# A change to a kernel

A Trainium2 kernel in Tile. Each change is traced through the code before it is run; then its result is given, and at the end why.

## The inputs

From the reference program:

~~~python
D_MODEL = 1024
BATCH = 1
SEQ = 1024
DEPTH = 1
N_META = 16
SB_HEADS = 8
SB_HEAD_DIM = 64
SB_WIDTH = SB_HEADS * SB_HEAD_DIM
SB_BLOCK = 128
GDN_HEADS = 4
GDN_HEAD_DIM = 128
GDN_WIDTH = GDN_HEADS * GDN_HEAD_DIM
GDN_CHUNK = 64
CONV_WIDTH = 4
MIX_WIDTH = SB_WIDTH + GDN_WIDTH
IN_WIDTH = 3 * SB_WIDTH + 4 * GDN_WIDTH + 2 * GDN_HEADS
N_GROUPS = 4
EXPERTS_PER_GROUP = 8
N_EXPERTS = N_GROUPS * EXPERTS_PER_GROUP
TOP_K = 2
D_EXPERT = 256
LN_EPS = 1e-5
RMS_EPS = 1e-6
DEEPNORM_ALPHA = float((2 * DEPTH) ** 0.25)
DEEPNORM_BETA = float((8 * DEPTH) ** -0.25)
kernel_name = "hymba_stickbreak_gdn_hmoe_deepnorm"
_first_inputs = setup_inputs
_narrow_inputs = setup_inputs
~~~

The reference program's inputs, by name, type and shape:

~~~text
x: float32 [1, 1024, 1024]
meta_tokens: float32 [16, 1024]
ln_in_g: float32 [1024]
ln_in_b: float32 [1024]
w_in: float32 [1, 1024, 3592]
conv_w: float32 [1, 4, 1536]
a_log: float32 [1, 4]
dt_bias: float32 [1, 4]
sb_norm_g: float32 [1, 64]
gdn_norm_g: float32 [1, 128]
w_out: float32 [1, 1024, 1024]
ln1_g: float32 [1, 1024]
ln1_b: float32 [1, 1024]
w_group: float32 [1, 1024, 4]
b_group: float32 [1, 4]
w_expert: float32 [1, 1024, 32]
b_expert: float32 [1, 32]
w1: float32 [1, 32, 1024, 256]
w3: float32 [1, 32, 1024, 256]
w2: float32 [1, 32, 256, 1024]
ln2_g: float32 [1, 1024]
ln2_b: float32 [1, 1024]
~~~

## The kernel

This version passes the check below. Parts that the changes do not touch are left out, as marked.

~~~python
from contextlib import ExitStack
import concourse.bass as bass
import concourse.tile as tile
from concourse import mybir
from concourse._compat import with_exitstack
from concourse.masks import make_identity
F32 = mybir.dt.float32
F32R = mybir.dt.float32r
I32 = mybir.dt.int32
AF = mybir.ActivationFunctionType
ALU = mybir.AluOpType
AX = mybir.AxisListType.X
PSUM = bass.MemoryType.PSUM
DRAM = bass.MemoryType.DRAM
P = 128
D = 1024
KT = 8
SEQ = 1024
NT = 8
NM = 16
L = SEQ + NM
HA = 8
DH = 64
HG = 4
NE = 32
# ... lines 26 to 32 stand in the diff
RBF, VBF = 2, 2
# ... lines 34 to 56 stand in the diff
RT = 2
GB = 3 * HA * DH
LN_EPS = 1e-5
RMS_EPS = 1e-6
# ... lines 61 to 67 stand in the diff
ALPHA = float(2.0 ** 0.25)
SCALE = DH ** -0.5
CH = [(0, 348), (348, 346), (694, 346)]
def span(t):
    return (NM, 0) if t == NT else (P, NM + t * P)
class Trunk:
    def __init__(self, ctx, tc, a, out, dump):
        self.ctx, self.tc, self.nc, self.a, self.out, self.dump = ctx, tc, tc.nc, a, out, dump
    def pool(self, name, side, **kw):
        return self.tc.tile_pool(name=name, bufs=1, side=side, reuse_waits="tile", **kw)
    def psum(self, name):
        return self.tc.tile_pool(name=name, bufs=1, space=PSUM, reuse_waits="tile")
    def bcast(self, ap1d, n):
        return bass.AP(tensor=ap1d.tensor, offset=ap1d.offset, ap=[[0, P], [1, n]])
    def split(self, src, hi, lo, eng=None):
        self.nc.scalar.activation(hi, src, AF.Copy)
        (eng or self.nc.vector).tensor_tensor(lo, src, hi.bitcast(F32), op=ALU.subtract)
    def rsqrt_into(self, o, ss, scale, eps):
        n, p = ss.shape[-1], ss.shape[0]
        self.nc.vector.tensor_scalar(o, ss, float(scale), float(eps), op0=ALU.mult, op1=ALU.add)
        self.nc.gpsimd.tensor_tensor(o, o, self.mhalf[:p, :1].to_broadcast([p, n]), op=ALU.pow)
    def ln_stats(self, src, p, eps=LN_EPS, raw=False):
        nc, small = self.nc, self.small
        st = small.tile([P, 2, 6], F32, name="lnst")
        for c in range(2):
            nc.vector.bn_stats(st[:p, c], src[:p, c * 512:(c + 1) * 512])
        mv = small.tile([P, 2], F32, name="lnmv")
        nc.vector.bn_aggr(mv[:p], st[:p].rearrange("p a b -> p (a b)"))
        rs = small.tile([P, 2], F32, name="lnrs")
        self.rsqrt_into(rs[:p, 0:1], mv[:p, 1:2], 1.0, eps)
        if raw:
            return mv, rs
        nc.vector.scalar_tensor_tensor(rs[:p, 1:2], mv[:p, 0:1], -1.0, rs[:p, 0:1],
                                       op0=ALU.mult, op1=ALU.mult)
        return rs
    def ln_apply(self, src, p, rs, xn):
        return self.nc.scalar.activation(xn[:p], src[:p], AF.Identity, bias=rs[:p, 1:2], scale=rs[:p, 0:1])
    def consts(self):
        nc, ctx, tc = self.nc, self.ctx, self.tc
        cst = ctx.enter_context(tc.tile_pool(name="cst", bufs=1))
        self.dram = dram = ctx.enter_context(tc.tile_pool(name="dram", bufs=1, space=DRAM))
        self.small = ctx.enter_context(tc.tile_pool(name="small", bufs=3))
        self.ident = cst.tile([P, P], F32, name="ident")
        make_identity(nc, self.ident)
# ... lines 112 to 117 left out
        self.hscr = dram.tile([SEQ, D], F32, name="hscr")
        self.zgd = dram.tile([SEQ, 512], F32, name="zgd")
        self.kqvd = dram.tile([P, 3 * HG, L], F32, name="kqvd")
        self.qkd = dram.tile([HA, 2, P, L], F32, name="qkd")
# ... lines 122 to 128 stand in the diff
        self.tri = vp.tile([P, P], F32, name="tri")
        nc.gpsimd.affine_select(out=self.tri, in_=self.ones, pattern=[[1, P]], compare_op=ALU.is_ge,
                                fill=0.0, base=0, channel_multiplier=-1)
        self.ba = vp.tile([P, NT + 1, 2 * HG], F32, name="ba")
        nc.gpsimd.memset(self.ba[:, NT, :], 0.0)
        self.rows = {n: vp.tile([P, NT + 1, HG], F32, name=n) for n in
                     ("beta", "g", "gc", "gl", "egc", "ege", "egl", "rk", "rq", "ca", "c1", "c2", "s1", "s2",
                      "t1", "t2", "egn")}
    def route_tiles(self):
        hp = self.ctx.enter_context(self.pool("res", "left"))
        self.gate = hp.tile([P, NT, 2], F32, name="gate")
        self.pose = hp.tile([P, NT, 2], F32, name="pose")
        self.oh = hp.tile([P, NT, 2, NE], F32, name="oh")
        self.val = hp.tile([P, NT], F32, name="val")
# ... lines 143 to 150 left out
    def proj_tok(self, wh, wl, n, t, o, w0=0):
# ... lines 152 to 154 left out
        for kt in range(KT):
# ... lines 156 to 160 left out
    def proj_feat(self, w, c, o):
        nc = self.nc
        wh, wl = w
        c0, n = CH[c]
        for kt in range(KT):
# ... lines 166 to 168 left out
    def load_w(self, wp, src, n, tag, bufs):
        raw = wp.tile([P, KT, n], F32, name=tag + "r", bufs=bufs)
        self.nc.sync.dma_start(raw, src)
        return raw
    def split_w(self, wp, raw, n, tag, bufs):
        wh = wp.tile([P, KT, n], F32R, name=tag + "h", bufs=bufs)
        wl = wp.tile([P, KT, n], F32R, name=tag + "l", bufs=bufs)
# ... lines 176 to 179 left out
    def phase1(self):
# ... lines 181 to 184 left out
        hp = es.enter_context(self.pool("hT", "right"))
# ... lines 186 to 188 left out
        ps = es.enter_context(self.psum("ps1"))
# ... lines 190 to 234 left out
                    tp = ps.tile([P, 4, P], F32, name="tp", bufs=4)
# ... lines 236 to 269 left out
                    tp = ps.tile([P, 4, P], F32, name="tp", bufs=4).rearrange("p a b -> p (a b)")
                    nc.tensor.matmul(tp, self.ones[:1, :], dst[:1, cs], start=True, stop=True)
                    nc.scalar.activation(dst[:, cs], tp, AF.Copy)
            wvs = [[wp.tile([P, KT, 256], F32R, name=f"wv{x}", bufs=2) for x in "hl"] for _ in range(2)]
# ... lines 274 to 343 left out
        al = self.small.tile([P, 2 * HG], F32, name="al", bufs=1)
# ... lines 345 to 357 left out
            pg = ps.tile([P, 4, P], F32, name="tp", bufs=4)
# ... lines 359 to 380 left out
        v, s1, s2 = [r[n][:, :NT] for n in ("rq", "s1", "s2")]
# ... lines 382 to 384 left out
        nc.gpsimd.tensor_tensor(s2, s1, s1, op=ALU.mult)
    def phase1b(self, es, ps):
        nc, tc, a, r, small = self.nc, self.tc, self.a, self.rows, self.small
# ... lines 388 to 390 left out
        raws, ws = {}, {}
# ... lines 392 to 435 left out
        bp, gp = [None], [None]
# ... lines 437 to 450 left out
        pg = ps.tile([P, 4, P], F32, name="tp", bufs=4)
# ... lines 452 to 454 left out
            tk = ps.tile([P, 4, P], F32, name="tp", bufs=4)
            sq = pool.tile([P, P], F32, name="sq", bufs=1)
# ... lines 457 to 466 left out
            pb = ps.tile([P, 4, P], F32, name="tp", bufs=4)
# ... lines 468 to 484 left out
            pk = ps.tile([P, 4, P], F32, name="tp", bufs=4)
            for h in range(HG):
                nc.tensor.matmul(pk[:p, h, :p], kt[:, h, :p], kt[:, h, :p], start=True, stop=True)
            A = bp[0].tile([P, HG, P], F32, name="A", bufs=2)
# ... lines 489 to 495 left out
        def gl(t):
            _, off = span(t)
            kq = ks[t] = gp[0].tile([P, 2 * HG, P], F32, name="kq", bufs=2)
            nc.sync.dma_start(kq, self.kqvd[:, :2 * HG, off:off + P])
        def gbuild(t):
            kq = ks.pop(t)
            pq = ps.tile([P, 4, P], F32, name="tp", bufs=4)
            for h in range(HG):
                nc.tensor.matmul(pq[:, h], kq[:, h], kq[:, HG + h], start=True, stop=True)
            G = gp[0].tile([P, HG, P], F32, name="G", bufs=2)
# ... lines 506 to 511 left out
        bs, fs, gs = ExitStack(), ExitStack(), ExitStack()
# ... lines 513 to 520 left out
        qk, solve, invert, meta = self.qk_stage(ps, ws, prep_load, prep_split, qp)
        def chain():
# ... lines 523 to 557 left out
            yield from invert()
        inv = chain()
        step = [0]
        conv = {s: i for s, (k, i) in enumerate(jobs) if k == "g"}
        for s, (k, i) in enumerate(jobs + [("", 0)] * 2):
            for c, _ in enumerate(cv0(s, i) if k == "g" else qk(s, i) if k == "q" else range(3)):
                step[0] = s
                if s > HG:
                    for _ in range(CA if s <= 2 * HG else CB):
                        next(inv, None)
                if c == 0:
                    if s - 1 in conv:
                        cv1(conv[s - 1])
                        cv2(conv[s - 1])
# ... lines 572 to 578 stand in the diff
    def qk_stage(self, ps, ws, prep_load, prep_split, qp):
        nc, r = self.nc, self.rows
        B = 32
        def qk(i, h):
            hi = qp.tile([P, L], F32R, name="qhi", bufs=1)
            lo = qp.tile([P, L], F32R, name="qlo", bufs=1)
            for c, (c0, n) in enumerate(CH):
                o = ps.tile([P, 512], F32, name="pj", bufs=3)
                self.proj_feat(ws[i], c, o)
                self.split(o[:, :n], hi[:, c0:c0 + n], lo[:, c0:c0 + n])
# ... lines 589 to 592 left out
            eng = nc.scalar if h in QSC else nc.sync
            eng.dma_start(self.qkd[h, 0], hi.bitcast(F32))
            eng.dma_start(self.qkd[h, 1], lo.bitcast(F32))
        def subst(sp, src, p, n, xdst, xtdst):
# ... lines 597 to 604 left out
            for j in range(n - 1):
                m = n - 1 - j
                tv = tmp[:p, :m, :j + 1]
# ... lines 608 to 619 left out
        def levels(lp, w):
# ... lines 621 to 623 left out
            A = lp.tile([P, 8, P], F32, name="Al", bufs=2)
# ... lines 625 to 634 left out
            pp = ps.tile([P, 8, 64], F32, name="tp", bufs=4)
# ... lines 636 to 647 left out
            pz = ps.tile([P, 8, 64], F32, name="tp", bufs=4)
# ... lines 649 to 659 left out
            pp = ps.tile([P, 8, 64], F32, name="tp", bufs=4)
# ... lines 661 to 665 left out
            pz = ps.tile([P, 8, 64], F32, name="tp", bufs=4)
# ... lines 667 to 685 left out
        def uw(lp, t, Z):
            p, _ = span(t)
            kv = kvs.pop(t)
            o = lp.tile([P, 3 * HG, P], F32, name="kuw", bufs=2)
            tk = ps.tile([P, 4, P], F32, name="tp", bufs=4)
            for h in range(HG):
                nc.tensor.transpose(tk[:p, h], kv[:, h, :p], self.ident)
            tv = ps.tile([P, 4, P], F32, name="tp", bufs=4)
# ... lines 694 to 706 left out
                pw = ps.tile([P, 4, P], F32, name="tp", bufs=4)
# ... lines 708 to 710 left out
            pu = ps.tile([P, 4, P], F32, name="tp", bufs=4)
# ... lines 712 to 717 left out
        def invert():
            with self.pool("lev", "right") as lp:
# ... lines 720 to 723 left out
                yield from uw(lp, NT, Zm)
                for w in range(NT // 2):
                    for Z in levels(lp, w):
                        yield
                    for t in (2 * w, 2 * w + 1):
                        if t + 1 < NT:
                            kv_load(lp, t + 1)
                        yield from uw(lp, t, Z[:, t % 2 * HG:(t % 2 + 1) * HG])
        def meta(sp):
            def ld(ab):
# ... lines 734 to 752 stand in the diff
        es, zs, gs_, os_, hs_ = [ExitStack() for _ in range(5)]
        ps = zs.enter_context(self.psum("ps2"))
        ZC, TBC = [Z1], [TB]
        ap = es.enter_context(self.pool("att", "left"))
        self.wos = ExitStack()
        wp = self.wp = self.wos.enter_context(self.pool("wo", "right"))
        wo = {}
        for k in (4, 6):
            w = [wp.tile([P, 4, 512], F32R, name=f"wo{k}{x}") for x in "hl"]
            for i in range(4):
                wo[k + i // 2, i % 2] = [v[:, i] for v in w]
        for s in range(2):
            for k in range(4):
                wo[k, s] = [wp.tile([P, 512], F32R, name="w13" + x, bufs=8) for x in "hl"]
        hp = hs_.enter_context(self.pool("half", "right"))
        gp = gs_.enter_context(self.pool("gdn", "right"))
# ... lines 769 to 781 stand in the diff
            mm = ap.tile([P, WU], F32, name="mm", bufs=MB)
            be = ap.tile([P, WU], F32, name="be", bufs=BB)
            for c0 in range((N - 1) // zc * zc, -1, -zc):
                c1 = min(N, c0 + zc)
# ... lines 786 to 792 stand in the diff
                            for k, st_ in ((kh, True), (kl, False)):
                                nc.tensor.matmul(z[:, s0 - c0:s1 - c0], q, k[:, s0 - b0:s1 - b0],
                                                 start=st_, stop=not st_)
                nc.scalar.activation(mm[:, c0:c1], z[:, :c1 - c0], AF.Sigmoid, scale=-SCALE)
                nc.scalar.activation(be[:, c0:c1], z[:, :c1 - c0], AF.Sigmoid, scale=SCALE)
            for v, fill in ((mm, 1.0), (be, 0.0)):
                for e in (N, ns[0]):
                    nc.gpsimd.affine_select(out=v[:, e - P:e], in_=v[:, e - P:e], pattern=[[-1, P]],
                                            compare_op=ALU.is_gt, fill=fill, base=0, channel_multiplier=1)
            st[h, u] = (mm, be)
        def at_b(h, u):
            mm, be = st[h, u]
# ... lines 805 to 813 left out
        def at_c(h, u):
            mm, be = st.pop((h, u))
            ns = widths(u)
            bl_ = blocks(u)
            wts_ = []
            for g0_ in range(0, len(bl_), 8):
                wt = ap.tile([P, 8, P], F32, name="wt", bufs=WB)
                for g in range(g0_, min(g0_ + 8, len(bl_)), 4):
                    bs = bl_[g:g + 4]
                    tp = ps.tile([P, 4, P], F32, name="tp", bufs=TBC[0])
                    for j, (kb, i) in enumerate(bs):
                        c = ns[0] * i + NM + kb * P
                        nc.tensor.transpose(tp[:, j], be[:, c:c + P], self.ident)
                    nc.scalar.activation(wt[:, g - g0_:g - g0_ + len(bs)], tp[:, :len(bs)], AF.Copy)
                wts_ += [wt[:, j] for j in range(8)]
            tp = ps.tile([P, 4, P], F32, name="tp", bufs=TBC[0])
            for i in range(2):
                nc.tensor.transpose(tp[:NM, i], be[:, ns[0] * i:ns[0] * i + NM], self.ident)
            wm = ap.tile([NM, 2, P], F32, name="wm", bufs=1)
# ... lines 833 to 839 stand in the diff
            hs = slice(h * DH, (h + 1) * DH)
            wt, wm = st.pop((h, u, "w"))
            for i in range(2):
                nc.tensor.matmul(op[i * DH:(i + 1) * DH], vm[:, hs], wm[:, i], start=True, stop=False)
# ... lines 844 to 877 stand in the diff
            nc.sync.dma_start(raw, a["w_out"][:, WK[i // 4] + i // 2 % 2, c:c + 512])
            return raw
        def wo_split(i, raw):
            self.split(raw, *wo[WK[i // 4] + i // 2 % 2, i % 2])
        ch, SS = {}, [None]
        def col(ap2, p):
            return ap2[:p, :, None].to_broadcast([p, HG, P])
        def tg():
            return ps.tile([P, 4, P], F32, name="tg", bufs=TG)
        def g_load(t):
            p, off = span(t)
            c = ch[t] = {}
            c["kuw"] = k = gp.tile([P, 3 * HG, P], F32, name="kuw", bufs=KB)
            ks = slice(HG if t == NT - 1 else 0, (2 if t == NT else 3) * HG)
            nc.sync.dma_start(k[:p, ks], self.kud[:p, t, ks])
            c["ke"], c["u"], c["w"] = [k[:, i * HG:(i + 1) * HG] for i in range(3)]
            if t == NT:
                return
            c["q"] = gp.tile([P, HG, P], F32, name="q", bufs=2)
# ... lines 897 to 903 stand in the diff
            if t == NT:
                c["v"] = c["u"]
                return
# ... lines 907 to 909 left out
            c["v"] = gp.tile([P, HG, P], F32, name="v", bufs=2)
            nc.vector.tensor_tensor(c["v"], pv, c["u"], op=ALU.add)
# ... lines 912 to 936 left out
                nc.tensor.matmul(po[:, h], c["G"][:, h], c["v"][:, h], start=True, stop=True)
            nc.vector.tensor_tensor(c["o"], po, c["o"], op=ALU.add)
        def g4(t):
# ... lines 940 to 943 left out
            sq = gp.tile([P, HG, P], F32, name="mg", bufs=1)
# ... lines 945 to 947 left out
            nc.vector.tensor_tensor(f, f, r["s2"][:, t], op=ALU.mult)
            self.rsqrt_into(f, f, 1.0 / P, RMS_EPS)
            nc.vector.tensor_tensor(f, f, r["s1"][:, t], op=ALU.mult)
            mg = gp.tile([P, HG, P], F32, name="mg", bufs=1).rearrange("p h d -> p (h d)")
            mv = mg.rearrange("p (h d) -> p h d", h=HG)
            nc.gpsimd.tensor_tensor(mv, o1, col(f, P), op=ALU.mult)
            nc.gpsimd.tensor_tensor(mg, mg, c["zg"], op=ALU.mult)
# ... lines 955 to 971 left out
        F = 512
        self.h1d = self.dram.tile([SEQ, D], F32, name="h1d")
        self.res = self.dram.tile([SEQ, D], F32, name="res")
# ... lines 975 to 982 left out
        nc.gpsimd.memset(acc, 0.0)
        T = [dict() for _ in range(NT)]
        gdone = [0]
# ... lines 986 to 992 stand in the diff
            O["wr"] = op.tile([P, KT, 36], F32, name="wr")
            O["br"] = op.tile([P, 36], F32, name="br")
            O["triS"] = op.tile([P, P], F32, name="triS")
# ... lines 996 to 1000 left out
            nc.sync.dma_start(O["g1"], self.bcast(a["ln1_g"], D))
            nc.sync.dma_start(O["b1"], self.bcast(a["ln1_b"], D))
            nc.sync.dma_start(O["wr"], a["w_r"])
            nc.sync.dma_start(O["br"], self.bcast(a["b_r"], 36))
# ... lines 1005 to 1008 left out
            O["wg"] = op.tile([P, KT, 36], F32, name="wg")
        def fold():
            O["cg"] = cg = O["op"].tile([P, 2, 36], F32, name="cg")
            gb, wg = O["gb"], O["wg"]
            nc.gpsimd.tensor_tensor(wg, O["wr"], gb[:, 0, :, None].to_broadcast([P, KT, 36]), op=ALU.mult)
            pc = ps.tile([P, 4, P], F32, name=TQ[0], bufs=TQ[1])
            for kt in range(KT):
                nc.tensor.matmul(pc[:, 0, :36], ones, wg[:, kt], start=(kt == 0), stop=(kt == KT - 1))
            for kt in range(KT):
                nc.tensor.matmul(pc[:, 1, :36], gb[:, 1, kt:kt + 1].to_broadcast([P, P]), O["wr"][:, kt],
                                 start=(kt == 0), stop=(kt == KT - 1))
            nc.vector.tensor_copy(cg, pc[:, :2, :36])
            nc.vector.tensor_tensor(cg[:, 1], cg[:, 1], O["br"], op=ALU.add)
        def ht_load(t):
            T[t]["ht"] = ht = hp.tile([P, D], F32, name="ht", bufs=HB)
            nc.sync.dma_start(ht, self.hscr[t * P:(t + 1) * P, :])
# ... lines 1025 to 1098 stand in the diff
                tp = ps.tile([P, 4, P], F32, name=TQ[0], bufs=TQ[1])
                for j in range(4):
                    kt = g * 4 + j
# ... lines 1102 to 1116 stand in the diff
            n = t1 - t0
            ts = slice(t0, t1)
            rp = O["op"]
            def tl(name, *shape):
                return rp.tile([P, RT] + list(shape), F32, name=name, bufs=3 if name == "fm" else 1)[:, :n]
            def bc(ap2, k):
                return ap2[:, :, None].to_broadcast([P, n, k])
# ... lines 1124 to 1137 left out
            lg = O["lg"][:, ts]
# ... lines 1139 to 1162 left out
            for t in range(n):
                for k in range(2):
                    nc.vector.tensor_tensor(oh[:, t0 + t, k].rearrange("p (g e) -> p g e", g=4),
                                            oh4[:, t, :, None].to_broadcast([P, 4, 8]),
                                            oe[k][:, t:t + 1, :].to_broadcast([P, 4, 8]), op=ALU.mult)
            ohs, rv = O["ohs"], O["rv"]
            nc.vector.tensor_tensor(ohs[:, ts], oh[:, ts, 0], oh[:, ts, 1], op=ALU.add)
# ... lines 1170 to 1172 left out
            nc.vector.tensor_reduce(sx, ex, axis=AX, op=ALU.add)
            nc.vector.tensor_scalar(sx, sx, ALPHA, None, op0=ALU.mult)
            nc.vector.reciprocal(sx, sx)
            nc.vector.tensor_tensor(gate[:, ts], gate[:, ts], bc(sx, 2), op=ALU.mult)
            for i, v in ((0, val[:, ts, None, None].to_broadcast([P, n, 2, NE])),
                         (1, gate[:, ts, :, None].to_broadcast([P, n, 2, NE]))):
                nc.vector.tensor_tensor(rv[:, ts, :, i], oh[:, ts], v, op=ALU.mult)
# ... lines 1180 to 1186 stand in the diff
                nc.tensor.matmul(ppv[:, t + 1:], ones, ohs[:, t0 + t:t0 + t + 1].to_broadcast([P, n - 1 - t, NE]),
                                 start=False, stop=False)
            nc.tensor.matmul(ppv, ones, cum[:, None, :].to_broadcast([P, n, NE]), start=False, stop=True)
            px = O["op"].tile([P, PX, 2, NE], F32, name="px", bufs=1)[:, :n]
            nc.vector.tensor_tensor(px, oh[:, ts], ppv[:, :, None, :].to_broadcast([P, n, 2, NE]), op=ALU.mult)
# ... lines 1192 to 1198 stand in the diff
                    nc.vector.tensor_scalar(ohp, slots, pose[:, t, k:k + 1], None, op0=ALU.is_equal)
# ... lines 1200 to 1224 stand in the diff
                pre(s)
                with tc.high_priority(offset=AO):
                    if 0 <= s - 3 < N:
                        at_d(*units[s - 3])
                    if 0 <= s - 2 < N:
                        at_c(*units[s - 2])
                    if AB and 0 <= s - 1 < N:
                        at_b(*units[s - 1])
                    if AB and s < N:
                        at_a(*units[s])
                mid(s)
                with tc.high_priority(offset=AO):
                    if not AB and 0 <= s - 1 < N:
# ... lines 1238 to 1281 stand in the diff
        ps = zs2.enter_context(self.psum("ps4"))
        TQ[:] = ["tq", 3, "o", 4]
# ... lines 1284 to 1306 stand in the diff
        nc.vector.tensor_scalar(n1, pn[:, :NE], 127.0, None, op0=ALU.add)
        nc.vector.tensor_scalar(n1, n1, 7, None, op0=ALU.logical_shift_right)
        nc.vector.tensor_scalar(self.nx, n1, -1.0, 0.0, op0=ALU.add, op1=ALU.max)
        nc.vector.tensor_tensor_scan(self.ob, self.nx, self.nx, 0.0, op0=ALU.add, op1=ALU.bypass)
# ... lines 1311 to 1316 stand in the diff
    def load_raw(self, n=1, eng=None):
        order = [(0, 0), (0, 1)] + [w for e in range(1, NE) for w in ((e, 0), (e, 1), (e - 1, 2))] + [(NE - 1, 2)]
        for _ in range(n):
            i = len(self.raws)
            if i == 3 * NE:
                return
            j = i % (RA + RB + 4 + RC) - 4
            if j < 0:
                raw = self.wp.tile([P, 4, 512], F32, name=f"wo{8 + j // 2 * 2}{'hl'[j % 2]}")
            else:
                k = 0 if j < RA else 1 if j < RA + RB else 2
                raw = self.rawp[k].tile([P, 4, 512], F32, name="raw", bufs=(RA, RB, RC)[k])
            e, c = order[len(self.raws)]
            (eng or self.nc.sync).dma_start(raw, self.a["w13"][e][:, c * 4:c * 4 + 4] if c < 2 else self.a["w2"][e])
            self.raws[e, c] = raw
    def split_k(self, raws, ks, pieces, pool=(), last=False):
        nc = self.nc
        for k in ks:
            raw = raws[k // 4][:, k % 4]
            if k in NAT:
                pieces[k] = raw
                continue
            pl, w = (self.wp, ("w13", 8)) if k < KT or last else (self.mp, ("w2", 4))
            wh, wl = [pl.tile([P, 512], F32R, name=w[0] + x, bufs=w[1]) for x in "hl"]
            nc.scalar.activation(wh, raw, AF.Copy)
            (nc.gpsimd if k in pool else nc.vector).tensor_tensor(wl, raw, wh.bitcast(F32), op=ALU.subtract)
            pieces[k] = (wh, wl)
    def raws_of(self, e):
        return [self.raws.get((e, c)) for c in range(3)]
# ... lines 1346 to 1350 left out
    def phase4(self):
        nc, a, tc = self.nc, self.a, self.tc
        F = 512
# ... lines 1354 to 1358 left out
        ps = pss.enter_context(self.psum("ps4"))
# ... lines 1360 to 1364 left out
        def loads(w13, w2):
            raws = []
            for s in range(3):
                raw = self.rawp[0].tile([P, 4, F], F32, name="raw", bufs=RA)
                nc.sync.dma_start(raw, w13[:, s * 4:s * 4 + 4] if s < 2 else w2)
                raws.append(raw)
            return raws
# ... lines 1372 to 1375 left out
        def xpose(x):
            tps = []
            for g in range(2):
                tp = ps.tile([P, 4, P], F32, name="tp", bufs=2)
                for j in range(4):
                    kt = g * 4 + j
# ... lines 1382 to 1416 left out
            al = mp.tile([P, 2, P], F32R, name="al", bufs=1)
# ... lines 1418 to 1423 left out
                py = ps.tile([P, F], F32, name="py", bufs=3)
# ... lines 1425 to 1500 left out
        ys.append([fp.tile([P, D], F32R, name=f"y{x}") for x in "hl"])
# ... lines 1502 to 1510 left out
        sq = mp.tile([P, KT, P], F32R, name="xh", bufs=1).rearrange("p a b -> p (a b)")
# ... lines 1512 to 1541 left out
            pa = ps.tile([P, 512], F32, name="py", bufs=3)
# ... lines 1543 to 1582 left out
        st = [fp.tile([P, 4], F32, name=f"st{t}") for t in range(NT)]
        rs = [fp.tile([P, 2], F32, name=f"rs{t}") for t in range(NT)]
# ... lines 1585 to 1669 left out
~~~

## The check

Each version is built for the chip and then run in the instruction-level simulator with its race detector on. The run must end, and the outputs must be finite and agree with the reference within bounds. A version can fail by a data race, a semaphore race, a deadlock, NaN or inf, wrong values, a read of memory that it has not written, or a refusal by the build. The simulator fills memory that was never written with NaN and refuses most reads of bytes that still belong to an earlier tile. Tile gives a tile its slot at its first write; tiles of one tag take their slots in the order in which the code first writes them, while other ready work may be reordered; a deadlock over slots is found when the kernel is built.

## Change 1, to the kernel above

~~~diff
--- before.py
+++ after.py
@@ -26,7 +26,6 @@
 DE = 256
 NTH = NT * HG
 WK = (4, 6, 0, 2)
-U1 = 24
 XTB = 6
 DVF = (0, 1)
 WVP, LX, LX2, GD = ((0, 1),), 1, 3, 1
@@ -34,23 +33,16 @@
 TV, TO = (4, 6, 7), (0, 0.75, 1.25, 2.5, 3.25, 4, 4.75)
 TA = (0, 1, 2, 3, 4, 5, 6, 7)
 SP0 = 0
-PX, CH_ = 6, 4
-H0, HG_, GS = 10, (1, 2), (3, 1)
+PX = 2
+PS, PN = 14, (3, 5)
 XB2, MH = 2, 2
 RX = 1
-SPH = (0, 2, 4, 6, 6, 8, 8)
-SEQ3 = "A1 L4 b04 B1 L4 H5 A9 a46 L3 G3 b46 H6 p0 G9 B9 a67 p1 |0 O2 O1 H7 O9 p2 R3 b68 p5"
 XN = 3
 YB = 2
-SPK = (0, 1, 2, 3, 4, 5, 6, 7)
-SPK1 = ()
 NAT = (6, 7)
-HB, WS = 3, 2
-PGN = (1, 1, 1, 3, 3, 3, 3, 3, 3, 3, 3)
+HB, WS = 3, 1
 TB2 = 2
 TG, Z1 = 2, 512
-Q1 = 6 * P
-G2 = 3
 WU = 2 * NM + 15 * P
 MB, BB, WB, TB = 2, 2, 2, 3
 RA, RB, RC = 5, 6, 2
@@ -61,7 +53,6 @@
 CA, CB = 2, 2
 SCR = 2048
 GQ = 1
-LH = ((), (0, 1))
 QSC = (7,)
 KB = 2
 AO, AB = 100, 0
@@ -122,7 +113,6 @@
         self.Ad = dram.tile([P, NTH, P], F32, name="Ad")
         self.Gd = dram.tile([P, NTH, P], F32, name="Gd")
         self.kud = dram.tile([P, NT + 1, 3 * HG, P], F32, name="kud")
-        self.mixa = [dram.tile([Q1, n], F32, name=f"mixa{i}") for i, n in enumerate((384, 128))]
         self.mixg = dram.tile([SEQ, 512], F32, name="mixg")
         self.route_tiles()
         vp = self.vp = self.stack_v.enter_context(self.pool("attv", "left"))
@@ -572,7 +562,7 @@
             if s == 3 * HG + 3:
                 self.aqk = self.stack_v.enter_context(self.pool("aqk", "left"))
                 self.qk = {}
-                self.load_h(0, 0, Q1)
+                self.load_h(0, 0)
         for _ in inv:
             pass
         xs.close()
@@ -734,19 +724,19 @@
                 nc.sync.dma_start(ab[:HG], self.md[0])
             yield from subst(sp, ld, HG, NM, None, self.md[1].rearrange("h i c -> h (i c)"))
         return qk, solve, invert, meta
-    def load_h(self, h, q0, nq):
+    def load_h(self, h, u):
         nc = self.nc
-        nk = NM + q0 + nq
-        qk = self.aqk.tile([P, Q1 + 2 * (NM + Q1)], F32R, name="qk", bufs=2)
+        nq, nk, q0 = 2 * P, NM + (2 * u + 2) * P, NM + 2 * u * P
+        qk = self.aqk.tile([P, 2 * P + 2 * L], F32R, name="qk", bufs=2)
         qs, kh, kl = qk[:, :nq], qk[:, nq:nq + nk], qk[:, nq + nk:nq + 2 * nk]
         for s in range(2):
             hs = slice(s * DH, (s + 1) * DH)
-            nc.sync.dma_start(qs[hs].bitcast(F32), self.qkd[h, s, 0:DH, NM + q0:NM + q0 + nq])
+            nc.sync.dma_start(qs[hs].bitcast(F32), self.qkd[h, s, 0:DH, q0:q0 + nq])
         for s in range(2):
             hs = slice(s * DH, (s + 1) * DH)
             last = nc.sync.dma_start(qk[hs, nq:nq + 2 * nk].rearrange("p (s n) -> p s n", s=2).bitcast(F32),
                                      self.qkd[h, :, DH:, :nk].rearrange("s p n -> p s n"))
-        self.qk[h, q0] = (qs, kh, kl)
+        self.qk[h, u] = (qs, kh, kl)
         return last
     def phase2(self):
         nc, tc, a, r, small = self.nc, self.tc, self.a, self.rows, self.small
@@ -769,13 +759,12 @@
         gs = ap.tile([P, DH], F32, name="gs")
         nc.sync.dma_start(gs, self.bcast(a["sb_norm_g"], DH))
         vt, vm = self.vt, self.vm
-        qk, st, pvs = self.qk, {}, {}
+        qk, st, pvs, MS, adone = self.qk, {}, {}, {}, [0]
         load_h = self.load_h
         def widths(u):
             return [NM + P * (2 * u + 1 + i) for i in range(2)]
         def at_a(h, u):
-            q0 = 0 if 2 * u * P < Q1 else Q1
-            qs, kh, kl = qk[h, q0]
+            qs, kh, kl = qk.pop((h, u))
             zc = ZC[0]
             ns = widths(u)
             N = sum(ns)
@@ -786,7 +775,7 @@
                 z = ps.tile([P, zc], F32, name="z", bufs=2)
                 for i in (1, 0):
                     b0 = ns[0] * i
-                    q = qs[:, (2 * u + i) * P - q0:(2 * u + i + 1) * P - q0]
+                    q = qs[:, i * P:(i + 1) * P]
                     for lo in range(c0, c1, 512):
                         s0, s1 = max(lo, b0), min(lo + 512, c1, b0 + ns[i])
                         if s0 < s1:
@@ -833,7 +822,7 @@
             nc.scalar.activation(wm, tp[:NM, :2], AF.Copy)
             st[h, u, "w"] = (wts_, wm)
         def at_d(h, u):
-            j = u if u < 3 else h % 4
+            j = h % 4
             if j == 0:
                 pvs[0] = ps.tile([P, 4, P], F32, name="pv", bufs=1)
             op = pvs[0][:, j]
@@ -844,34 +833,28 @@
             for (kb, i), w in zip(blocks(u), wt):
                 nc.tensor.matmul(op[i * DH:(i + 1) * DH], vt[:, kb, hs], w,
                                  start=False, stop=(kb == 2 * u + i))
-            if u < 3 and j == 2:
-                at_e(3)
-                m, c = (0, h * DH) if h < 6 else (1, (h - 6) * DH)
-                nc.sync.dma_start(self.mixa[m].rearrange("(t p) c -> p t c", p=P)[:, :, c:c + DH], st["mo"])
-            elif j == 3:
-                at_e(4, h // 4)
-        def at_e(n, g=None):
+            if j == 3:
+                at_e(u, h // 4)
+        def at_e(u, g):
+            if g == 0:
+                MS[u] = [ap.tile([P, 512], F32, name=f"ms{i}", bufs=2) for i in range(2)]
             os_ = ap.tile([P, 4, P], F32, name="os")
-            nc.scalar.activation(os_[:, :n], pvs[0][:, :n], AF.Copy)
+            nc.scalar.activation(os_, pvs[0], AF.Copy)
             tp = ps.tile([P, 4, P], F32, name="tp", bufs=TBC[0])
-            for u in range(n):
-                nc.tensor.transpose(tp[:, u], os_[:, u], self.ident)
-            tv = tp[:, :n].rearrange("p u (i d) -> p (u i) d", d=DH)
-            sq = ap.tile([P, 4, P], F32, name="os").rearrange("p u (i d) -> p (u i) d", d=DH)[:, :2 * n]
+            for j in range(4):
+                nc.tensor.transpose(tp[:, j], os_[:, j], self.ident)
+            tv = tp.rearrange("p u (i d) -> p (u i) d", d=DH)
+            sq = ap.tile([P, 4, P], F32, name="os").rearrange("p u (i d) -> p (u i) d", d=DH)
             nc.scalar.activation(sq, tv, AF.Square)
-            rs = small.tile([P, NT], F32, name="ars")[:, :2 * n]
+            rs = small.tile([P, NT], F32, name="ars")
             nc.vector.tensor_reduce(rs, sq, axis=AX, op=ALU.add)
             self.rsqrt_into(rs, rs, 1.0 / DH, RMS_EPS)
-            nc.vector.tensor_tensor(sq, tv, rs[:, :, None].to_broadcast([P, 2 * n, DH]), op=ALU.mult)
-            if g is None:
-                nc.gpsimd.tensor_tensor(sq, sq, gs[:, None, :].to_broadcast([P, 2 * n, DH]), op=ALU.mult)
-                st["mo"] = sq
-                return
+            nc.vector.tensor_tensor(sq, tv, rs[:, :, None].to_broadcast([P, NT, DH]), op=ALU.mult)
             for i in range(2):
-                eng = nc.gpsimd if i else nc.vector
-                eng.tensor_tensor(O["ms"][i][:, g * 256:(g + 1) * 256].rearrange("p (h d) -> p h d", d=DH),
-                                  sq.rearrange("p (h i) d -> p h i d", i=2)[:, :, i],
-                                  gs[:, None, :].to_broadcast([P, 4, DH]), op=ALU.mult)
+                nc.vector.tensor_tensor(MS[u][i][:, g * 256:(g + 1) * 256].rearrange("p (h d) -> p h d", d=DH),
+                                        sq.rearrange("p (h i) d -> p h i d", i=2)[:, :, i],
+                                        gs[:, None, :].to_broadcast([P, 4, DH]), op=ALU.mult)
+            adone[0] = 2 * u + g + 1
         def wo_load(i):
             raw = hp.tile([P, 512], F32, name="wst", bufs=1)
             c = i % 2 * 512
@@ -897,7 +880,7 @@
             nc.sync.dma_start(c["q"], self.kqvd[:, HG:2 * HG, off:off + p])
             c["G"] = gp.tile([P, HG, P], F32, name="G", bufs=2)
             nc.sync.dma_start(c["G"], self.Gd[:, t * HG:(t + 1) * HG, :])
-            c["zg"] = gp.tile([P, 512], F32, name="zg", bufs=2)
+            c["zg"] = gp.tile([P, 512], F32, name="zg", bufs=1)
             nc.sync.dma_start(c["zg"], self.zgd[t * P:(t + 1) * P, :])
         def g1(t):
             c, S = ch[t], SS[0]
@@ -986,7 +969,6 @@
         O, TQ = {}, ["tp", TB, "tg", TG]
         def open_out():
             op = O["op"] = os_.enter_context(self.pool("outp", "right"))
-            O["ms"] = [op.tile([P, 512], F32, name=f"ms{i}") for i in range(2)]
             O["lg"] = op.tile([P, NT, 36], F32, name="lg")
             O["g1"] = op.tile([P, D], F32, name="g1")
             O["b1"] = op.tile([P, D], F32, name="b1")
@@ -1025,74 +1007,108 @@
         def mix_load(t):
             T[t]["mg"] = mg = hp.tile([P, 512], F32, name="mxg", bufs=XB2)
             nc.sync.dma_start(mg, self.mixg[t * P:(t + 1) * P, :])
-        def mix_split(t, mx):
-            m = [hp.tile([P, 4, P], F32R, name=f"m{x}", bufs=MH) for x in "hl"]
+        def mix_split(parts):
+            n = sum(j1 - j0 for _, j0, j1 in parts)
+            m = [hp.tile([P, 4, P], F32R, name=f"m{x}", bufs=MH)[:, :n] for x in "hl"]
             tp = ps.tile([P, 4, P], F32, name=TQ[0], bufs=TQ[1])
-            for j in range(4):
-                nc.tensor.transpose(tp[:, j], mx[:, j * P:(j + 1) * P], self.ident)
-            self.split(tp, *m)
-            T[t]["m"] = m
-        def omm(t, s, k0, al):
-            ht, (mh, ml) = T[t]["ht"], T[t]["m"]
+            i = 0
+            for mx, j0, j1 in parts:
+                for j in range(j0, j1):
+                    nc.tensor.transpose(tp[:, i], mx[:, j * P:(j + 1) * P], self.ident)
+                    i += 1
+            self.split(tp[:, :n], *m)
+            return m
+        def omm(t, s, terms, al):
+            ht = T[t]["ht"]
             o = ps.tile([P, 4, P], F32, name=TQ[2], bufs=TQ[3]).rearrange("p a b -> p (a b)")
             ns = slice(s * F, (s + 1) * F)
-            for j in range(4):
-                wh, wl = wo[k0 + j, s]
-                nc.tensor.matmul(o, mh[:, j], wh, start=(j == 0), stop=False)
+            for i, (k, (mh, ml), j) in enumerate(terms):
+                wh, wl = wo[k, s]
+                nc.tensor.matmul(o, mh[:, j], wh, start=(i == 0), stop=False)
                 nc.tensor.matmul(o, mh[:, j], wl, start=False, stop=False)
-                nc.tensor.matmul(o, ml[:, j], wh, start=False, stop=(j == 3))
+                nc.tensor.matmul(o, ml[:, j], wh, start=False, stop=(i == len(terms) - 1))
             nc.vector.scalar_tensor_tensor(ht[:, ns], ht[:, ns], al, o, op0=ALU.mult, op1=ALU.add)
-        def hgen():
-            while gdone[0] < 1:
-                yield
-            mix_load(0)
-            ht_load(0)
-            for t in range(NT):
-                mix_split(t, T[t]["mg"])
-                yield
-                omm(t, 0, 4, ALPHA)
-                if t + 1 < NT:
-                    while gdone[0] < t + 2:
-                        yield
-                    mix_load(t + 1)
-                    ht_load(t + 1)
-                yield
-                omm(t, 1, 4, ALPHA)
-                nc.sync.dma_start(self.hscr[t * P:(t + 1) * P, :], T[t]["ht"])
-                yield
-        def s0(t):
-            ht_load(t)
-            if t < 6:
-                ma = O["op"].tile([P, 512], F32, name="mxa", bufs=1)
-                nc.sync.dma_start(ma[:, :384], self.mixa[0][t * P:(t + 1) * P, :])
-                nc.sync.dma_start(ma[:, 384:], self.mixa[1][t * P:(t + 1) * P, :])
-            else:
-                ma = O["ms"][t - 6]
-            yield
-            mix_split(t, ma)
-        def s1(t):
-            c = T[t]
-            ht = c["ht"]
-            for s in range(2):
-                omm(t, s, 0, 1.0)
-                yield
-            if t < 6:
-                rs = self.ln_stats(ht, P)
-                self.ln_apply(ht, P, rs, ht)
-                for v, w in ((O["g1"], ALU.mult), (O["b1"], ALU.add)):
-                    nc.vector.tensor_tensor(ht, ht, v, op=w)
-            else:
-                c["st"] = mv, rs = self.ln_stats(ht, P, raw=True)
-                yield
-                nc.vector.scalar_tensor_tensor(rs[:, 1:2], mv[:, 0:1], -1.0, rs[:, 0:1], op0=ALU.mult, op1=ALU.mult)
-                self.ln_apply(ht, P, rs, ht)
-                for v, w in ((O["g1"], ALU.mult), (O["b1"], ALU.add)):
-                    for h in range(2):
-                        (nc.gpsimd if h in LH[t - 6] else nc.vector).tensor_tensor(
-                            ht[:, h * F:(h + 1) * F], ht[:, h * F:(h + 1) * F], v[:, h * F:(h + 1) * F], op=w)
+        def norm1(t):
+            ht = T[t]["ht"]
+            mv, rs = T[t]["st"]
+            for h in range(2):
+                ns = slice(h * F, (h + 1) * F)
+                nc.vector.scalar_tensor_tensor(ht[:, ns], ht[:, ns], mv[:, 0:1], O["g1"][:, ns],
+                                               op0=ALU.subtract, op1=ALU.mult)
+            for h in range(2):
+                ns = slice(h * F, (h + 1) * F)
+                nc.vector.scalar_tensor_tensor(ht[:, ns], ht[:, ns], rs[:, 0:1], O["b1"][:, ns],
+                                               op0=ALU.mult, op1=ALU.add)
             nc.sync.dma_start(self.h1d[t * P:(t + 1) * P, :], ht)
             nc.sync.dma_start(self.res[t * P:(t + 1) * P, :], ht)
-        def s2(t):
+        def ogen(t):
+            u, i = t // 2, t % 2
+            mg = mix_split([(T[t]["mg"], 0, 4)])
+            yield
+            terms = [(4 + j, mg, j) for j in range(4)]
+            if t >= 4:
+                for s in range(2):
+                    omm(t, s, terms, ALPHA)
+                    yield
+                return
+            ma = mix_split([(MS[u][i], 0, 4)])
+            yield
+            for s in range(2):
+                omm(t, s, terms + [(j, ma, j) for j in range(4)], ALPHA)
+                yield
+            yield from fin1(t)
+        def fin1(t):
+            T[t]["st"] = self.ln_stats(T[t]["ht"], P, raw=True)
+            norm1(t)
+            yield
+            s2(t)
+            nc.vector.tensor_tensor(O["lg"][:, t], T[t]["pl"], O["br"], op=ALU.add)
+            yield
+        def hgen():
+            def loads(t):
+                ht_load(t)
+                mix_load(t)
+            loads(0)
+            for t in range(NT):
+                u = t // 2
+                if t + 1 < NT:
+                    loads(t + 1)
+                while t < 4 and adone[0] < 2 * u + 2:
+                    yield
+                yield from ogen(t)
+                if t >= 4:
+                    nc.sync.dma_start(self.hscr[t * P:(t + 1) * P, :], T[t]["ht"])
+                elif t % 2:
+                    choose(t - 1, t + 1)
+                    yield
+                    place(t - 1, t + 1)
+                    yield
+            self.load_raw(4)
+            for t in (4, 5):
+                ht_load(t)
+            while adone[0] < 6:
+                yield
+            for t in (4, 5):
+                ma = mix_split([(MS[2][t - 4], 0, 4)])
+                yield
+                for s in range(2):
+                    omm(t, s, [(j, ma, j) for j in range(4)], 1.0)
+                    yield
+                yield from fin1(t)
+            choose(4, 6)
+            yield
+            for t in (6, 7):
+                ht_load(t)
+            place(4, 6)
+            yield
+            while adone[0] < 7:
+                yield
+            ma = mix_split([(MS[3][i], 0, 2) for i in range(2)])
+            for t in (6, 7):
+                for s in range(2):
+                    omm(t, s, [(j, ma, 2 * (t - 6) + j) for j in range(2)], 1.0)
+                yield
+        def s2(t, w="wr"):
             h1 = T[t]["ht"]
             hT = O["op"].tile([P, KT, P], F32, name="h1T", bufs=1)
             for g in range(2):
@@ -1102,15 +1118,13 @@
                     nc.tensor.transpose(tp[:, j], h1[:, kt * P:(kt + 1) * P], self.ident)
                 nc.scalar.activation(hT[:, g * 4:g * 4 + 4], tp, AF.Copy)
             pl = ps.tile([P, 4, P], F32, name=TQ[0], bufs=TQ[1])[:, 0, :36]
-            st = T[t].get("st")
             for kt in range(KT):
-                nc.tensor.matmul(pl, hT[:, kt], O["wg" if st else "wr"][:, kt], start=(kt == 0), stop=(kt == KT - 1))
-            if st is None:
-                nc.vector.tensor_tensor(O["lg"][:, t], pl, O["br"], op=ALU.add)
-                return
-            mv, rs = st
+                nc.tensor.matmul(pl, hT[:, kt], O[w][:, kt], start=(kt == 0), stop=(kt == KT - 1))
+            T[t]["pl"] = pl
+        def s3(t):
+            mv, rs = T[t]["st"]
             lg, cg = O["lg"][:, t], O["cg"]
-            nc.vector.scalar_tensor_tensor(lg, cg[:, 0], mv[:, 0:1], pl, op0=ALU.mult, op1=ALU.subtract)
+            nc.vector.scalar_tensor_tensor(lg, cg[:, 0], mv[:, 0:1], T[t]["pl"], op0=ALU.mult, op1=ALU.subtract)
             nc.vector.tensor_scalar(rs[:, 1:2], rs[:, 0:1], -1.0, None, op0=ALU.mult)
             nc.vector.scalar_tensor_tensor(lg, lg, rs[:, 1:2], cg[:, 1], op0=ALU.mult, op1=ALU.add)
         def choose(t0, t1, hook=lambda i: None):
@@ -1180,7 +1194,7 @@
         def place(t0, t1):
             n, ts = t1 - t0, slice(t0, t1)
             ohs, rv = O["ohs"], O["rv"]
-            pp = ps.tile([P, 4, P], F32, name="rq", bufs=1).rearrange("p a b -> p (a b)")[:, :n * NE]
+            pp = ps.tile([P, 4, P], F32, name=TQ[0], bufs=TQ[1]).rearrange("p a b -> p (a b)")[:, :n * NE]
             nc.tensor.matmul(pp, O["triS"], ohs[:, ts].rearrange("p t e -> p (t e)"), start=True, stop=False)
             ppv = pp.rearrange("p (t e) -> p t e", e=NE)
             for t in range(n - 1):
@@ -1192,7 +1206,7 @@
             nc.vector.tensor_reduce(pose[:, ts], px, axis=AX, op=ALU.add)
             for t in range(t0, t1):
                 nc.vector.tensor_tensor(cum, cum, ohs[:, t], op=ALU.add)
-            pa = ps.tile([P, 4, P], F32, name="rq", bufs=1)[:, 0, :2 * NE]
+            pa = ps.tile([P, 4, P], F32, name=TQ[0], bufs=TQ[1])[:, 0, :2 * NE]
             for t in range(t0, t1):
                 for k in range(2):
                     ohp = O["op"].tile([P, P], F32, name="ohp", bufs=4)
@@ -1200,25 +1214,9 @@
                     nc.tensor.matmul(pa, ohp, rv[:, t, k].rearrange("p a e -> p (a e)"),
                                      start=(t == t0 and k == 0), stop=(t == t1 - 1 and k == 1))
             nc.vector.tensor_tensor(acc, acc, pa, op=ALU.add)
-        units = [(h, u) for h in range(HA) for u in range(3)] + [(h, 3) for h in range(HA)]
+        units = [(h, u) for u in range(4) for h in range(HA)]
         gen = gseq()
         zs2 = ExitStack()
-        def p3gen():
-            z = s0(0)
-            next(z)
-            for t in range(6):
-                for _ in z:
-                    pass
-                yield
-                z = s0(t + 1)
-                if t < 5:
-                    next(z)
-                yield from s1(t)
-                if t >= 1:
-                    s2(t - 1)
-                    if t % 2 == 0 and t <= CH_:
-                        choose(t - 2, t)
-                yield
         def att(units, pre, mid):
             N = len(units)
             for s in range(N + 3):
@@ -1238,44 +1236,35 @@
                         at_b(*units[s - 1])
                     if not AB and s < N:
                         at_a(*units[s])
-        wraw = [None]
-        def pre1(s):
-            if s < U1 and s % 3 == 1:
-                h = s // 3 + 1
-                wraw[0] = load_h(h, 0, Q1) if h < HA else load_h(0, Q1, SEQ - Q1)
-            i = s - WS
+        wraw, wi = [None], [-2 * WS]
+        def pre(s):
+            if s + 1 < len(units):
+                wraw[0] = load_h(*units[s + 1])
+            wo_step()
+        def wo_step():
+            i = wi[0]
+            wi[0] += 1
             if 0 < i <= 16:
                 wo_split(i - 1, wraw[1])
             if 0 <= i < 16:
                 with tc.issue_after(wraw[0].ins):
                     wraw[1:] = [wo_load(i)]
-        def mid1(s):
-            for _ in range(GS[0] if s < G2 else GS[1]):
+        hg = hgen()
+        self.raws = {}
+        def mid(s):
+            wo_step()
+            for _ in range(2):
                 if next(gen, 0) == 0 and "op" not in O:
                     gs_.close()
                     open_out()
-        pg = p3gen()
-        def pre(s):
-            pre1(s)
-            if s >= U1 and s + 1 - U1 < HA:
-                load_h(s + 1 - U1, Q1, SEQ - Q1)
-        hg = hgen()
-        self.raws = {}
-        def mid(s):
-            mid1(s)
-            if s >= H0:
-                for _ in range(HG_[0] if s < U1 else HG_[1]):
-                    if next(hg, 0) == 0 and not self.raws:
-                        self.load_raw(4)
-            if "op" in O and "cg" not in O:
-                fold()
-            if s >= U1 + 3:
-                for _ in range(PGN[s - U1]):
-                    next(pg, None)
+                    fold()
+            if s >= PS and "op" in O:
+                for _ in range(PN[s >= 3 * HA]):
+                    next(hg, None)
         att(units, pre, mid)
-        for g in (hg, pg):
-            for _ in g:
-                pass
+        for _ in hg:
+            pass
+        ma = mix_split([(MS[3][i], 2, 4) for i in range(2)])
         es.close()
         self.stack_v.close()
         zs.close()
@@ -1284,23 +1273,31 @@
         self.rawp = [self.ctx.enter_context(self.pool("rawa", "left"))]
         self.rb = ExitStack()
         self.rawp.append(self.rb.enter_context(self.pool("rawb", "left")))
-        def run(gen, n=99):
-            for _ in range(n):
-                next(gen, None)
-        n67 = [s0(6), s0(7)]
-        o67 = [s1(6), s1(7)]
         self.man, self.pcs0 = ExitStack(), {}
-        def split(i):
-            self.split_k(self.raws_of(0), range(SPH[i], SPH[i + 1]), self.pcs0, SPK)
-        steps = {"L": self.load_raw,
-                 "A": lambda n: run(n67[0], n), "B": lambda n: run(n67[1], n),
-                 "G": lambda n: run(o67[0], n), "O": lambda n: run(o67[1], n), "H": s2, "p": split,
-                 "a": choose, "b": place, "R": lambda n: choose(7, 8, lambda i: split(n + i)),
-                 "|": lambda n: self.man.enter_context(tc.manual_schedule())}
-        for w in SEQ3.split():
-            steps[w[0]](*[int(x) for x in w[1:]])
+        self.man.enter_context(tc.manual_schedule())
+        def split(k0, k1):
+            self.split_k(self.raws_of(0), range(k0, k1), self.pcs0)
+        self.load_raw(11)
+        split(0, 1)
+        for t in (6, 7):
+            st = [small.tile([P, 2, 6], F32, name="lnst"), small.tile([P, 2], F32, name="lnmv"),
+                  small.tile([P, 2], F32, name="lnrs")]
+            T[t]["st"] = st[1:]
+            for s in range(2):
+                omm(t, s, [(2 + j, ma, 2 * (t - 6) + j) for j in range(2)], 1.0)
+                nc.vector.bn_stats(st[0][:, s], T[t]["ht"][:, s * F:(s + 1) * F])
+            nc.vector.bn_aggr(st[1], st[0].rearrange("p a b -> p (a b)"))
+            self.rsqrt_into(st[2][:, 0:1], st[1][:, 1:2], 1.0, LN_EPS)
+            if t == 6:
+                split(1, 2)
+            s2(t, "wg")
+            norm1(t)
+            s3(t)
+        choose(6, 8)
+        place(6, 8)
         self.index(acc[:, :NE], NE, self.ix)
         nc.vector.tensor_copy(self.gsl, acc[:, NE:])
+        split(2, 6)
         pn = ps.tile([P, 4, P], F32, name=TQ[0], bufs=TQ[1])[:, 0]
         nc.tensor.matmul(pn[:, :NE], ones, cum, start=True, stop=True)
         n1 = small.tile([P, NE], I32, name="n1", bufs=1)
@@ -1311,6 +1308,7 @@
         nc.vector.tensor_copy(self.nov, self.ob[:1, NE - 1:])
         nc.vector.tensor_tensor(self.ob, self.ob, self.nx, op=ALU.subtract)
         self.dump("nov", self.nov)
+        split(6, 8)
         os_.close()
         hs_.close()
         zs2.close()
~~~

### Trace

1. Hunks in order.
- Constants: drops `U1`, `CH_`, `H0`, `HG_`, `GS`, `SPH`, `SEQ3`, `SPK`, `SPK1`, `PGN`, `Q1`, `G2`, `LH`; adds `PS, PN`; `PX` 6→2, `WS` 2→1.
- `consts`: DRAM `mixa` removed.
- `load_h(h, u)`: 256 queries per load; tag `qk`, 2 slots.
- `at_a` pops `qk`; `at_d`/`at_e` work in groups of four heads and write `MS[u]`, tags `ms0`/`ms1`, 2 slots in `att`.
- `zg` 2→1 slots; `O["ms"]` removed.
- `mix_split`, `omm`, `norm1`, `ogen`, `fin1`, `hgen`, `s2`, `s3` rewritten.
- `place`: PSUM tag `rq` replaced by `TQ[0]`.
- Units are now u-major; `pre`/`mid`, `wo_step` new; the tail is straight-line under `manual_schedule`.

2. `load_h` shapes. The old width is 768 + 2·(16+768) = 2336; the new one is 256 + 2·1040 = 2336, so no growth. At u=3, `nk` = 16+8·128 = 1040 = `L`, and 256+2080 fills the tile exactly. Queries run `q0` = 16+768 = 784 to 1040. In `at_a`, `qs[:, i*P:(i+1)*P]` covers 0..256, and `k[:, s0-b0:s1-b0]` reaches at most `ns[1]` = 16+128·(2u+2) = `nk`. No read passes the loaded part.

3. Are the `qk` slots and keys consistent? `self.load_h(0, 0)` loads unit 0. `pre(s)` loads `units[s+1]`; the `at_a` of s-1 was emitted before it, so two slots suffice. The `wraw[0] = load_h(...)` line precedes every `wo_load`, and `load_h` returns its last DMA, so `.ins` exists.

4. `wo_step`: `wi` starts at -2. pre(0) has i=-2, mid(0) i=-1, pre(1) i=0 (load), mid(1) i=1 (split 0, load 1), and pre(9) i=16 (split 15). All of `wo` is written by s=9. `hgen` starts at s≥14, so `omm` never reads unwritten weights.

5. `at_d`: units run h=0..7 inside each u, so j=0..3 twice. `pv` is allocated at j==0 and read whole at j==3, after all four columns are written. Each `start=True` clears bits over bank × quadrant, as the Trainium skill's PSUM page says, but each column's group is finished before the next begins and data is untouched. Heads land at `g*256 + j*64`; the row tile is t=2u+i, matching the `(h i)` split. Correct.

6. When does `hgen` start? `open_out` happens when `gen` is exhausted. In the old code `p3gen` used `O["op"]` first at s=27, after 3·3+25 = 34 calls of `gen`, so it yields at most 33 times. At two calls per step the 34th call falls in mid(16). `hgen` therefore starts between s=14 and s=16, after every `mixg` store has been emitted, which makes the dropped `gdone` waits unnecessary.

7. Can `MS` deadlock on two slots? `MS[2]` is first written when unit 19 reaches `at_d`, s=22; it takes the slot of `MS[0]`. `hgen` reads `MS[0][0]` in its 2nd next and `MS[0][1]` in its 8th (six yields per t). From s=16 at three nexts per step, the 8th is in mid(18). `MS[3]` is first written at s=30; `MS[1][1]` is read in the 22nd next (14 for t=0,1 with choose and place, 6 for t=2, then two), in mid(23). All readers precede the rewrite in the code. Closed.

8. Python waits. `adone` becomes 2 at s=10, 4 at s=18, 6 at s=26, 7 at s=30. `while t < 4 and adone[0] < 2*u+2` guarantees that both 256-column halves are written. The t=6,7 part waits for 7 and reads columns 0..255 of `MS[3]`, written by g=0. Columns 256..511 are read by the final `mix_split(..., 2, 4)`, after `att` ends (adone 8) and before `es.close()`. No unwritten columns are read, and `for _ in hg` ends.

9. `ht`, three slots: t=0..7 in order, each slot reused after its predecessor's `fin1` or its store to `hscr`. Then 4, 5 are reloaded, then 6, 7. Tile 11 reuses the slot of the reloaded 4, already finished by `fin1(4)`. `mxg`: `loads(2)` comes after `ogen(0)`. `mh`/`ml`: `mg` and `ma` are both live at most, two slots. Fine.

10. Arithmetic. t<4: one group of 8 terms with `ALPHA`. t=4..7: `ALPHA` with terms 4..7, stored, reloaded, then added with 1.0. t=6,7: j 0,1 with `wo[0..1]`, then `wo[2..3]`; `ma` column `2*(t-6)+j` follows the part order MS[3][0], MS[3][1]. `norm1` gives (x-mean)·g, then ·rs + b. `s3` gives rs·(pl - mean·cg0) + cg1, with `pl` from the raw `ht` and `wg`, because `s2(t, "wg")` precedes `norm1`. In `fin1`, `wr` meets the normalized `ht` and `br` is added. All agree.

11. PSUM. ps2: z 2 + tp 3 + pv 1 + tg 2 = 8 banks. ps4: tq 3 + o 4 = 7, with `rq` gone. `pl` is read before another two `tq`/`tp` tiles follow, and `pp` with `pa` fit in three slots. Each vector instruction has at most one PSUM tensor input.

12. Weight slots in the tail. `wo_split` writes `w13` tags in order wo[0,0]..wo[3,1], slots 0..7. `split(0,1)` and `split(1,2)` take slots of `wo[0..1]`, whose last readers are in `hgen`; if they took slots of `wo[2..3]`, the in-order schedule could stall on t=7. `split(2,6)` reaches slots of `wo[2..3]` only after t=7's `omm`. `load_raw(4)` reuses `wo4`/`wo6` after the loop over t=0..7, the last users of `wo[4..7]`. `load_raw(11)` then gives j=0..10, five in rawa and six in rawb. No cycle.

13. `zg` with one slot: the load for t+1 waits for `g4(t)`. That load is the last in `g_load`, and `g4(t)` needs only loads of chunk t and of the chunks before it. The order in `gseq` is left out, but no dependence from `g4(t)` onto the later load appears.

14. `choose`/`place` always get n=2, within `RT`=2 and `PX`=2. Rebinding `st` in the tail touches no closure called later. `SPK1` has no printed reader; any in left-out lines cannot be seen.

15. Space. `att` grows by 2·2·2 KiB = 8192 bytes. With `outp` open, `ms` (4096), `mxa` (2048) and `px` (1024) go: net +1024. With `gdn` open, `zg` gives back 2048: net +6144. The pools' other tiles are partly left out, so the total cannot be formed.

16. Weighing. Slot orders, column ranges, bank counts and formulas close. The riskiest new access is the write of `MS[2]` into the slot of `MS[0]`; it closes because `ma = mix_split([(MS[u][i], 0, 4)])` for t=0,1 is emitted by s=18, before s=22. The remaining doubt is the unformed space total, with a refusal by the build as the alternative. The forecast is a pass.

Verdict before the run: it passes the check (chance of passing: 75 in 100).

### Result

The version passed the check. It also gave the right result on a Trainium2 chip.

## Why change 1 passed

A near version read memory that it had not written, or went out of bounds:

~~~text
RuntimeError: Attempt to read data for sbuf tensor w13h_4793 (id: 401) accessed memory that's potentially conflicting with
  - hTl_127 (line 177, id: 44)
~~~

From that version to this one:

~~~diff
--- before.py
+++ after.py
@@ -41,5 +41,5 @@
 YB = 2
 NAT = (6, 7)
-HB, WS = 3, 2
+HB, WS = 3, 1
 TB2 = 2
 TG, Z1 = 2, 512
@@ -1237,9 +1237,12 @@
                     if not AB and s < N:
                         at_a(*units[s])
-        wraw = [None]
+        wraw, wi = [None], [-2 * WS]
         def pre(s):
             if s + 1 < len(units):
                 wraw[0] = load_h(*units[s + 1])
-            i = s - WS
+            wo_step()
+        def wo_step():
+            i = wi[0]
+            wi[0] += 1
             if 0 < i <= 16:
                 wo_split(i - 1, wraw[1])
@@ -1250,4 +1253,5 @@
         self.raws = {}
         def mid(s):
+            wo_step()
             for _ in range(2):
                 if next(gen, 0) == 0 and "op" not in O:
~~~

`omm` could most easily have read `wo` before its split was emitted. Tile can only order a read after a write that the code has already issued.

`ogen(0)` reads `wo[0..7, 0]` in the third next of `hgen`, and `hgen` starts between mid(14) and mid(16). `wo_step` runs in both `pre` and `mid` with `wi` starting at -2, so the last split (i=16) is issued in pre(9). The order is kept by the extra call in `mid`.

The near version advanced once per step with `i = s - WS` and `WS` = 2. Split i-1 then came at s = i+2: `wo[2, 0]` at 15, `wo[2, 1]` at 16, `wo[3, 0]` at 17, `wo[3, 1]` at 18. Even from mid(16), `omm(0, 0, ...)` read `wo[3, 0]` before its write.

The message shows a `w13h` read whose bytes still belong to `hTl`, a tile left from earlier. The tag `w13h` holds the high parts of `wo[0..3]`; which of them it was, the message does not say, and `wo[2, 0]` or `wo[3, 0]` is likely. The rule comes from the code and the check's own terms: the first write must be emitted before the first read.

The trace in hindsight. The forecast was right. Step 4 decided it: its count, "pre(9) i=16", against an `hgen` start at s≥14, is exactly the order that the near version broke. Step 16 ranked the `MS` slots as riskiest, while the near run points at the `wo` splits; step 4 had closed those, without noting how few steps separate the two. Step 13 rested on the left-out body of `gseq` and `g4`, step 6 on `gseq` as well, and step 15 could not form a space total. The pass settles the build's space, and shows that the single `zg` slot does not deadlock.

To carry over. When a consumer is moved earlier in an unrolled schedule, count the step at which each weight's first write is emitted and the step of its first read, for the last weight as well as the first.
